# A change to a kernel

A Trainium2 kernel in raw Bass. Each change is traced through the code before it is run; then its result is given, and at the end why.

## The inputs

From the reference program:

~~~python
D_MODEL = 1024
BATCH = 1
SEQ = 256
DEPTH = 1
DEC_BATCH = 8
DEC_SEQ = 1
PAST_LEN = 2048
PAGE_SIZE = 128
RET_HEADS = 4
RET_DK = 128
RET_DV = 256
RET_QK_W = RET_HEADS * RET_DK
RET_V_W = RET_HEADS * RET_DV
RET_CHUNK = 128
ROPE_BASE = 10000.0
GDN_HEADS = 8
GDN_DK = 128
GDN_DV = 128
GDN_QK_W = GDN_HEADS * GDN_DK
GDN_V_W = GDN_HEADS * GDN_DV
GDN_CHUNK = 64
CONV_W = 4
CONV_CH = 2 * GDN_QK_W + GDN_V_W
IN_SPLITS = (RET_QK_W, RET_QK_W, RET_V_W, RET_V_W, CONV_CH, GDN_V_W, GDN_HEADS, GDN_HEADS, D_MODEL, D_MODEL)
IN_WIDTH = sum(IN_SPLITS)
N_EXPERTS = 32
TOP_K = 4
D_FF = D_MODEL
SWIGLU_LIMIT = 7.0
SWIGLU_ALPHA = 1.702
MOE_BLOCK = 128
NORM_EPS = 1e-6
kernel_name = "hybrid_retention_gdn_moe_step"
~~~

The reference program's inputs, by name, type and shape:

~~~text
x_prompt: float32 [1, 256, 1024]
x_sample: float32 [8, 1, 1024]
state_ret: float32 [1, 8, 4, 128, 256]
state_gdn: float32 [1, 8, 8, 128, 128]
state_conv: float32 [1, 8, 3, 3072]
attn_norm_w: float32 [1, 1024]
w_in: float32 [1, 1024, 9232]
conv_w: float32 [1, 4, 3072]
a_log: float32 [1, 8]
dt_bias: float32 [1, 8]
gdn_norm_w: float32 [1, 128]
w_branch_a: float32 [1, 1024, 1024]
w_branch_b: float32 [1, 1024, 1024]
w_out: float32 [1, 1024, 1024]
ffn_norm_w: float32 [1, 1024]
w_router: float32 [1, 1024, 32]
b_router: float32 [1, 32]
w_gate_up: float32 [1, 32, 1024, 2048]
b_gate_up: float32 [1, 32, 2048]
w_down: float32 [1, 32, 1024, 1024]
b_down: float32 [1, 32, 1024]
final_norm_w: float32 [1024]
~~~

## The kernel

This version passes the check below. Parts that the changes do not touch are left out, as marked.

~~~python
from contextlib import ExitStack
import numpy as np
import concourse.bass as bass
from concourse import mybir
ALU = mybir.AluOpType
ACT = mybir.ActivationFunctionType
F32 = mybir.dt.float32
U32 = mybir.dt.uint32
I32 = mybir.dt.int32
AX = mybir.AxisListType
P = 128
D = 1024
KT = D // P
NB, PAST = 8, 2048
TOK = 256 + NB
TILES = [(0, P), (1, P), (2, NB)]
RH, RDV = 4, 256
# ... lines 18 to 24 left out
NBASE = 16
PW = 2048
PREG = 73728
AB = 7168
# ... lines 29 to 34 stand in the diff
C_DM = C_LVL + 3 * P
C_TRIG = C_DM + RH * P
C_QDT = C_TRIG + 3 * 2 * 2 * 64
# ... lines 38 to 73 left out
def build_layer(nc, d, o):
    with ExitStack() as ctx:
        base = [-(-nc.sbuf_base // 32) * 32]
        def at(name, offset, shape, dt=F32):
            return nc.alloc_sbuf_tensor_at(name, shape, dt, offset=offset)
# ... lines 79 to 85 left out
        def sem(name):
            return ctx.enter_context(nc.semaphore(name))
        def bank(i):
            return ctx.enter_context(nc.psum_tensor(f"bank{i}", [P, 512], F32))
        wreg = base[0]
# ... lines 91 to 101 left out
        p0 = base[0]
# ... lines 103 to 105 left out
        xr0 = base[0]
        XT = new("XT", [P, KT, TOK])
        base[0] = xr0 + 12288
        ht0 = base[0]
        HT = new("HT", [P, KT, TOK])
        k0 = base[0]
        K = new("K", [P, C_NC])
        wn0 = base[0]
        base[0] += 4096
        ed0 = base[0]
        edges = new("edges", [P, CCH, 11])
        cw = new("cw", [P, CCH, 4])
        ss = new("ss", [P, 3])
        rs = new("rs", [P, 3])
        eps = new("eps", [P, 1])
# ... lines 121 to 180 left out
        def mnew(name, shape, dt=F32):
            n = 4
            for x in shape[1:]:
                n *= x
            t = at(name, mb[0], shape, dt)
            mb[0] += -(-n // 32) * 32
            assert mb[0] <= p0 + PREG, mb[0]
            return t
        hrow = mnew("hrow", [P, 3, D])
        Lg, gt, eq, sel, ex = [mnew(n, [P, 3, NE]) for n in ("Lg", "gt", "eq", "sel", "ex")]
        mx = mnew("mx", [P, 3, 8])
        red = mnew("red", [P, 3])
        Z = mnew("Z", [P, 3, NE])
        R0 = mnew("R0", [P, 3, NE])
        R = mnew("R", [P, 3, NM * NE])
        cnt = mnew("cnt", [1, NE])
        NX = NE * (NM - 1)
        xval, xpre, xev = [mnew(n, [1, NX]) for n in ("xval", "xpre", "xev")]
        xql, xel = mnew("xql", [1, NEXTRA]), mnew("xel", [1, NEXTRA])
        xqi, xei, xni = mnew("xqi", [1, NEXTRA], I32), mnew("xei", [1, NEXTRA], I32), mnew("xni", [1, 1], I32)
# ... lines 201 to 207 stand in the diff
        XwT = at("XwT", xw0, [P, KT, TOK])
        sqt = at("sqt", p0 + 32768, [P, 2, TOK])
        lgc = at("lgc", ct0, [64, TOK])
        bgb = mnew("bgb", [P, 2, 512])
        XC = 4
# ... lines 213 to 224 stand in the diff
                                   for n in ("base_in", "base_U", "base_T")]
        ident = K[:, C_ID:C_ID + P]
        ones = K[:, C_ONE:C_ONE + P]
        diag = K[:, C_DIAG:C_GAM].rearrange("p (b m) -> p b m", b=NB)
        def quad(b, n=P):
            return b[:, 0:4 * n].rearrange("p (j n) -> p j n", j=4)
        def bc(ap, n, axis=2):
            a = ap.unsqueeze(axis)
# ... lines 233 to 240 stand in the diff
        class Order:
            def __init__(self, s, names):
                self.s, self.names, self.n = s, names, 0
# ... lines 244 to 250 left out
            def wait(self, eng, name):
                eng.wait_ge(self.s, self.value(name))
        s_const, s_sums, s_wn, s_tables = sem("s_const"), sem("s_sums"), sem("s_wn"), sem("s_tables")
# ... lines 254 to 280 left out
        DV = Order(sem("gdn_dve"), ["GB", "kd", "D.0", "min.0", "D.1", "min.1"] + [f"nk{q}" for q in range(4)]
# ... lines 282 to 301 left out
                   + ["od", "oqd", "lnd", "rrd"])
        PS = Order(sem("gds_pool"), ["qmg", "kmg", "qkp", "vm0", "vm1"])
        s_bw = [sem(f"s_bw{u}") for u in range(2)]
# ... lines 305 to 327 stand in the diff
            with eng.If(many > 0):
                with eng.Fori(0, NEXTRA) as j:
                    with eng.If(j < many):
                        body(j, j + NE)
        def chain(eng, s):
            n = [0]
            def link(ins):
                n[0] += 1
                ins.then_inc(s, 1)
                eng.wait_ge(s, n[0])
# ... lines 338 to 341 left out
        def _(sp):
# ... lines 343 to 352 left out
            sp.dma_start(prm[:, 0, :], d["a_log"].broadcast_to([P, GH])).then_inc(s_prm, 16)
            sp.dma_start(prm[:, 1, :], d["dt_bias"].broadcast_to([P, GH])).then_inc(s_prm, 16)
# ... lines 355 to 368 left out
            for b in range(KT):
                rows = slice(NBASE * b, NBASE * b + NBASE)
# ... lines 371 to 383 left out
            for f, g in ((T, base_T), (U, base_U)):
                for b in range(KT):
                    rows = slice(NBASE * b, NBASE * b + NBASE)
# ... lines 387 to 408 left out
            sp.dma_start(br[:, :], d["b_router"].broadcast_to([P, NE])).then_inc(s_wr, 16)
# ... lines 410 to 434 left out
                    sp.wait_ge(s_bt, 4 * r - 4)
                load_branch(r)
            def expert(table, e):
# ... lines 438 to 490 stand in the diff
        def _(pe):
            pe.wait_ge(s_const, 16)
            for c in (0, 2, 1):
                r = TILES[c][1]
                pe.wait_ge(s_x[c], 16)
                for k in range(KT):
                    if c < 2:
                        f = 256 * (k % 2) + P * c
                        t = pe.transpose(B[2 + k // 2][:, f:f + P], xtok[:, c, P * k:P * k + P], ident)
# ... lines 500 to 658 left out
            def turned(name, c, banks, first):
# ... lines 660 to 916 left out
            def score(m):
# ... lines 918 to 920 left out
                pe.matmul(B[2][0:32, 0:TOK], wr[:, m, :], XwT[:, m, :], start=(m == 0), stop=(m == KT - 1))
                pe.wait_ge(s_sqt, m + 1)
                pe.matmul(B[2][32:64, 0:TOK], K[:, C_ONE:C_ONE + 32], sqt[:, m % 2, :], start=(m == 0),
                          stop=(m == KT - 1)).then_inc(s_lg, 1)
            parts = [(c, g) for c in range(3) for g in range(2)]
            hbanks = [B[3], B[4], B[5], B[6], B[7], B[0]]
            def to_tokens(c, g, src, bank, done):
                r = TILES[c][1]
                for j in range(4):
                    t = pe.transpose(bank[0:r, P * j:P * j + P], src[:, 4 * g + j, P * c:P * c + r], ident)
                t.then_inc(done, 1)
            def normed_rows(n):
# ... lines 933 to 940 stand in the diff
                    score(m - 1)
            normed_rows(0)
# ... lines 943 to 946 left out
            for c, r in TILES:
# ... lines 948 to 951 left out
            for n in range(4):
                residual_rows(n)
            pe.wait_ge(s_sel, 1)
            for c, r in TILES:
# ... lines 956 to 960 left out
            for c, r in TILES:
# ... lines 962 to 964 left out
            def added(n):
                after(pe, m_acc, 3, n)
# ... lines 967 to 972 stand in the diff
                                      start=(c == 0), stop=(c == 2))
                t.then_inc(m_gx, 1)
            def turn_x(b):
                after(pe, m_gxev, 1, b, 1)
                after(pe, m_txev, 1, b)
                for j in range(4):
                    t = pe.transpose(B[4][:, P * j:P * j + P], xg[:, P * j:P * j + P], ident)
                t.then_inc(m_tx, 1)
# ... lines 981 to 1086 stand in the diff
                turn_x(b)
# ... lines 1088 to 1096 stand in the diff
            act.sem_inc(s_raw, 2)
            act.sem_inc(s_pfA, 2)
            act.dma_start(K[:, C_ID:C_ID + P], d["consts"][:, C_ID:C_ID + P]).then_inc(s_const, 16)
            act.dma_start(cwr[0:4 * CCH, :], d["conv_w"][0].rearrange("i (c p) -> (i c) p", p=P)).then_inc(s_cwr, 16)
            for i, n in enumerate(("attn_norm_w", "ffn_norm_w")):
# ... lines 1102 to 1105 left out
            for c in range(2):
                act.wait_ge(s_x[c], 16)
                nc.scalar.activation(sqx[:, :], xtok[:, c, :], ACT.Square, accum_out=ss[:, c:c + 1]).then_inc(s_ss, 1)
                act.wait_ge(s_ss, c + 1)
            act.wait_ge(s_ss2, 1)
            nc.scalar.activation(rs[:, :], ss[:, :], ACT.Sqrt, bias=eps[:, :], scale=1.0 / D).then_inc(s_rs, 1)
# ... lines 1112 to 1115 left out
            def raw_out(first, last):
                for t in range(first, last):
# ... lines 1118 to 1120 left out
                    nc.scalar.copy(edges[:, BLOCKS[t], :], B[t % 2][:, 253:264]).then_inc(s_raw, 1)
            raw_out(0, 1)
            act.wait_ge(s_ab, 1)
            nc.scalar.copy(abp[:, :], B[6][:, 0:TOK]).then_inc(s_abp, 1)
# ... lines 1125 to 1127 left out
            nc.scalar.activation(gt2[:, :, :], gt1[:, :, :], ACT.Exp, scale=-1.0).then_inc(s_ga, 1)
            nc.scalar.activation(prm[:, 0, :], prm[:, 0, :], ACT.Exp).then_inc(s_ga, 1)
            act.wait_ge(s_ga, 2)
            nc.scalar.activation(gt2[:, :, :], gt2[:, :, :], ACT.Ln, bias=K[:, C_ONE:C_ONE + 1]).then_inc(s_ga, 1)
# ... lines 1132 to 1228 left out
            def norm_roots(c):
                for i in range(2):
                    MS.wait(act, f"n{i}.{c}")
                    AS.did(nc.scalar.activation(half(chunk_of(2, c), i), quad(B[2 + i]), ACT.Ln, bias=eps[:, :],
                                                scale=1.0 / P), f"ln{i}.{c}")
# ... lines 1234 to 1301 left out
            for m in range(KT):
                act.wait_ge(s_ob, m + 1)
                after(act, s_lg, 1, m - 1)
                nc.scalar.activation(sqt[:, m % 2, :], XT[:, m, :], ACT.Square).then_inc(s_sqt, 1)
            act.wait_ge(s_lg, KT)
            nc.scalar.copy(lgc[:, :], B[2][0:64, 0:TOK]).then_inc(s_lgc, 1)
            act.wait_ge(s_lt, 1)
            for first, last, r in ((0, 2, P), (2, 3, NB)):
                sums = B[1][0:r, 0:192].rearrange("p (c n) -> p c n", c=3)[:, first:last, 32:33]
                nc.scalar.activation(rs[0:r, first:last].unsqueeze(2), sums, ACT.Sqrt, bias=eps[0:r, :], scale=1.0 / D
                                     ).then_inc(s_rs, 1)
            parts = [(c, g) for c in range(3) for g in range(2)]
            hbanks = [B[3], B[4], B[5], B[6], B[7], B[0]]
            act.wait_ge(s_rt, 1)
            for n, (c, g) in enumerate(parts):
                r = TILES[c][1]
# ... lines 1318 to 1330 stand in the diff
                after(act, m_gx, 1, b, 1)
                after(act, m_tx, 1, b)
# ... lines 1333 to 1339 stand in the diff
                after(act, m_act, 1, b)
# ... lines 1341 to 1375 stand in the diff
                rows_out(b)
                x_out(b)
                sigmoid(b)
                act_out(b)
# ... lines 1380 to 1392 stand in the diff
            g = nc.gpsimd
            def level_mask(lv, c, dst):
                PL.did(g.tensor_tensor(dst, Gb[:, c, GH:2 * GH, :], bc(K[:, C_LVL + P * (lv - 4):C_LVL + P * (lv - 3)], GH, 1),
# ... lines 1396 to 1459 left out
            for c in range(2):
                pool.wait_ge(s_rot, c + 1)
                g.tensor_tensor(kdr[:, c, :, :], qkr[:, c, 512:D].rearrange("p (h n) -> p h n", h=RH),
                                K[:, C_KD:C_KD + RH].unsqueeze(2).broadcast_to([P, RH, P]), ALU.mult).then_inc(s_kdr, 1)
# ... lines 1464 to 1470 left out
            def bias(b):
                after(pool, m_bgu, 16, b, 16)
                after(pool, m_b2, 1, b)
                pool.sem_inc(m_go)
                g.partition_broadcast(bgb[:, :, :].rearrange("p t n -> p (t n)"),
                                      bgu[:, 1, :, :].rearrange("o t n -> o (t n)")).then_inc(m_bh, 1)
                after(pool, m_bh, 1, b, 1)
                pool.sem_inc(m_go)
                g.partition_broadcast(bgb[0:64, :, :].rearrange("p t n -> p (t n)"),
                                      bgu[:, 0, :, :].rearrange("o t n -> o (t n)"), channels=64).then_inc(m_bb, 1)
# ... lines 1481 to 1484 left out
        def _(dve):
            link = chain(dve, dve_chain)
            v = nc.vector
            dve.sem_inc(s_cv, 2)
            dve.sem_inc(s_pfD, 2)
# ... lines 1490 to 1492 left out
            v.memset(ss[:, :], 1.0).then_inc(s_init, 1)
            dve.wait_ge(s_x[2], 16)
            link(v.tensor_tensor(sqx2[:, :], xtok[0:NB, 2, :], xtok[0:NB, 2, :], ALU.mult))
            v.tensor_reduce(ss[0:NB, 2:3], sqx2[:, :], AX.X, ALU.add).then_inc(s_ss2, 1)
            dve.wait_ge(s_tr, 1)
            v.tensor_copy(XT[:, :, 2 * P:TOK], B[6][:, 0:KT * NB].rearrange("p (k b) -> p k b", k=KT)).then_inc(s_xd, 1)
# ... lines 1499 to 1584 left out
            for c in range(2):
                DT = Gb[:, c, 0:GH, :]
                DV.did(v.tensor_tensor(DT, DT, bc(GBc[:, c, 0:GH], P, 2), ALU.subtract), f"D.{c}")
                DV.wait(dve, f"D.{c}")
# ... lines 1589 to 1691 left out
            for n, f, first in (("k", k4, 0), ("v", v4, 2 * P)):
                MS.wait(dve, "v")
                for j in range(4):
                    rows = slice(32 * j, 32 * j + NB)
# ... lines 1696 to 1704 left out
            for j in range(4):
                rows = slice(32 * j, 32 * j + NB)
# ... lines 1707 to 1745 left out
            def rotary():
# ... lines 1747 to 1750 left out
                for c in range(2):
                    for qk in range(2):
                        src, dst = [f[:, c, 512 * qk:512 * qk + 512].rearrange("p (h e n) -> p h e n", h=RH, e=2)
# ... lines 1754 to 1779 left out
                v.tensor_tensor(rq2[:, :, 1, :], rt[:, 2, 0:2], rt[:, 3, 0:2], ALU.add).then_inc(s_rot, 1)
# ... lines 1781 to 1833 left out
            def branch_out(m):
                dve.wait_ge(s_bt, m + 1)
                f = (gbT if m < KT else gaT)[:, m % KT, :]
                v.tensor_tensor(f, f, B[m % 2][:, 0:TOK], ALU.mult).then_inc(s_mul, 1)
                if m >= KT:
                    dve.wait_ge(s_mul, m + 1)
                    v.tensor_tensor(HT[:, m % KT, :], gbT[:, m % KT, :], f, ALU.add).then_inc(s_mix, 1)
# ... lines 1841 to 1845 left out
            for m in range(KT):
                dve.wait_ge(s_bt, 2 * KT + m + 1)
                v.tensor_tensor(XT[:, m, :], XT[:, m, :], B[m % 2][:, 0:TOK], ALU.add).then_inc(s_ob, 1)
                dve.wait_ge(s_ob, m + 1)
                v.tensor_scalar(XwT[:, m, :], XT[:, m, :], nw[:, 1, m:m + 1], None, ALU.mult).then_inc(s_xw, 1)
            dve.wait_ge(s_wr, 32)
            dve.wait_ge(s_rs, 3)
            v.reciprocal(rs[:, :], rs[:, :]).then_inc(s_rt, 1)
# ... lines 1854 to 1873 left out
            v.tensor_tensor(sel[:, :, :], gt[:, :, :], eq[:, :, :], ALU.add).then_inc(s_sel, 1)
# ... lines 1875 to 1877 left out
            link(v.tensor_reduce(red[:, :], ex[:, :, :], AX.X, ALU.add))
            link(v.reciprocal(red[:, :], red[:, :]))
            v.tensor_tensor(Z[:, :, :], ex[:, :, :], bc(red[:, :], NE, 2), ALU.mult).then_inc(s_zg, 1)
            dve.wait_ge(s_pos, 1)
            for c, r in TILES:
                t = v.scalar_tensor_tensor(R0[0:r, c, :], B[2][0:r, NE * c:NE * c + NE], 999.0, sel[0:r, c, :],
                                           ALU.add, ALU.mult)
            t.then_inc(s_tab, 1)
            dve.wait_ge(s_tab, 1)
            for c, r in TILES:
# ... lines 1888 to 1893 stand in the diff
                for m in range(NM):
                    t = v.tensor_scalar(R[0:r, c, NE * m:NE * m + NE], R0[0:r, c, :], -1000.0 - SLOTS * m, None,
                                        ALU.add)
            t.then_inc(s_tab, 1)
            dve.wait_ge(s_tab, 3)
            def extras():
# ... lines 1900 to 1902 left out
                link(v.tensor_tensor_scan(xpre[:, :], xev[:, :], xval[:, :], 0.0, ALU.mult, ALU.add))
                v.tensor_copy(xni[:, :], xpre[:, NX - 1:NX])
                for m in range(1, NM):
                    t = v.tensor_scalar(xev[:, NE * (m - 1):NE * m], K[0:1, C_QV:C_QV + NE], -float(NE), None, ALU.add)
# ... lines 1907 to 1920 left out
            def onehot(b, q):
                after(dve, m_gx, 1, b)
                for c, r in TILES:
                    t = v.tensor_scalar(O[0:r, c, :], K[0:r, C_SLOT:C_SLOT + SLOTS], scalar_of(R, r, c, q), None,
                                        ALU.is_equal)
                t.then_inc(m_O, 1)
            def weighted(b, q, e):
                after(dve, m_tc, 1, b)
                for c, r in TILES:
                    t = v.tensor_scalar(Ow[0:r, c, :], K[0:r, C_SLOT:C_SLOT + P], scalar_of(R, r, c, q),
# ... lines 1931 to 1937 stand in the diff
                v.tensor_tensor(lin[:, :], B[1][:, :], bgb[:, 1, :], ALU.add).then_inc(m_b2, 1)
                after(dve, m_b1, 1, b, 1)
                v.tensor_scalar(glu[:, :], glu[:, :], 7.0, None, ALU.min).then_inc(m_glu, 1)
                after(dve, m_b2, 1, b, 1)
                v.tensor_scalar(lin[:, :], lin[:, :], 7.0, -7.0, ALU.min, ALU.max).then_inc(m_lin, 1)
                after(dve, m_lin, 1, b, 1)
                after(dve, m_glu, 1, b, 1)
                v.scalar_tensor_tensor(lin[:, :], lin[:, :], 1.0, glu[:, :], ALU.add, ALU.mult).then_inc(m_lin2, 1)
                after(dve, m_lin2, 1, b, 1)
# ... lines 1947 to 1975 stand in the diff
                e = dve.value_load(xei[0:1, bass.ds(j, 1)], min_val=0, max_val=NE - 1)
                onehot(b, q)
                activate(b)
                weighted(b, q, e)
                accumulate(b + 1)
                after(dve, m_acc, 3, b, 6)
# ... lines 1982 to 1994 stand in the diff
_OUTS = [(1, 256, 1024), (8, 1, 1024), (1, 1, 4, 128, 256), (1, 1, 8, 128, 128), (1, 1, 3, 3072),
         (1, 8, 4, 128, 256), (1, 8, 8, 128, 128), (1, 8, 3, 3072)]
def kernel(**inputs):
# ... lines 1998 to 2001 left out
    for name in _INS + ["consts"]:
        a = np.ascontiguousarray(constants() if name == "consts" else inputs[name])
        arrays[f"in_{name}"] = a
        d[name] = nc.dram_tensor(f"in_{name}", a.shape, mybir.dt.from_np(a.dtype), kind="ExternalInput").ap()
    for i, shape in enumerate(_OUTS):
# ... lines 2007 to 2010 left out
~~~

## The check

Each version is built for the chip and then run in the instruction-level simulator with its race detector on. The run must end, and the outputs must be finite and agree with the reference within bounds. A version can fail by a data race, a semaphore race, a deadlock, NaN or inf, wrong values, a read of memory that it has not written, or a refusal by the build. The simulator fills memory that was never written with NaN and refuses most reads of bytes that still belong to an earlier tile. The race detector takes semaphore waits and drains, with what follows from them, as order. Queue order serves between TensorE's matmuls and transposes, except in the row-tile case below; on another engine it does not order a compute instruction's write after an earlier compute instruction's read, whatever the distance. It also counts as data races, when nothing orders them, two engines on one PSUM bank and 32-partition quadrant, reads included; two matmuls from different row tiles of one tiling mode into one bank and quadrant; and two Pool instructions in which different Q7 cores both read or both write the same 16 partitions, the cores being counted from each operand's start partition. A wait on an engine's compute instruction covers its earlier compute instructions. Most reads of SBUF or PSUM bytes last written under another tensor's name are refused, padding included.

## Change 1, to the kernel above

~~~diff
--- before.py
+++ after.py
@@ -29,6 +29,14 @@
 NE, TOPK, SLOTS = 32, 4, 64
 NM = -(-TOK // SLOTS)
 NEXTRA = (TOK * TOPK - NE) // SLOTS
+CHUNKS = [("gate_up", 0, k) for k in range(KT)]
+for b in range(1, NE):
+    CHUNKS += ([("gate_up", b, k) for k in range(4)] + [("down", b - 1, k) for k in range(2)]
+               + [("gate_up", b, k) for k in range(4, 6)] + [("down", b - 1, k) for k in range(2, 4)]
+               + [("gate_up", b, k) for k in range(6, 8)])
+CHUNKS += [("down", NE - 1, k) for k in range(4)]
+PLACE = {c: i for i, c in enumerate(CHUNKS)}
+RING = 16
 LOGG = [float(np.log1p(-np.exp2(np.float32(-5.0 - h)))) for h in range(RH)]
 C_ID, C_INC, C_ONE, C_D4 = 0, P, 2 * P, 3 * P
 C_LVL = C_D4 + 32
@@ -201,7 +209,7 @@
         O = mnew("O", [P, 3, SLOTS])
         Ow = mnew("Ow", [P, 3, P])
         ct0 = mb[0]
-        CT = mnew("CT", [P, TOK])
+        CT = mnew("CT", [P, 2 * P + 32])
         xw0 = mb[0]
         xg, glu, lin, xT = [mnew(n, [P, 512]) for n in ("xg", "glu", "lin", "xT")]
         mb[0] += 256
@@ -213,12 +221,13 @@
         xcmp, xtmp = [at(n, xr0 + 2048 * i, [1, XC, NX]) for i, n in enumerate(("xcmp", "xtmp"))]
         WN = at("WN", xr0, [P, D])
         wr, br = at("wr", wn0, [P, KT, NE]), at("br", wn0 + 1024, [P, NE])
-        X, Xd = at("X", ht0, [P, 2, D]), at("Xd", wn0, [NB, D])
+        X = at("X", ht0, [P, 2, D])
+        Xd, WNd, hd = [at(n, wn0 + 1024 * i, [P, 256]) for i, n in enumerate(("Xd", "WNd", "hd"))]
         bd = mnew("bd", [NE, D])
-        bgu, ZT = at("bgu", xr0 + 4096, [1, 2, 2, 512]), at("ZT", ed0, [NE, TOK])
+        bgu, ZT = at("bgu", xr0 + 4096, [1, 2, 2, 512]), at("ZT", ed0, [NE, 2 * P + 32])
         sg, ac, acT, yb = [at(n, k0 + 4 * C_LVL + 2048 * i, [P, 512]) for i, n in enumerate(("sg", "ac", "acT", "yb"))]
-        gus = [at(f"gus{k}", wreg + 8192 * k, [P, 2 * D]) for k in range(KT)]
-        dns = [at(f"dns{k}", (wreg + 65536 if k < 4 else p0 - 32768) + 8192 * k, [P, 2, D]) for k in range(KT)]
+        ring = [at(f"ring{k}", (wreg + 65536 + 8192 * k, wreg + 32768 + 8192 * (k - 4), p0 + 8192 * (k - 8),
+                                wreg + 8192 * (k - 12))[k // 4], [P, 2 * D]) for k in range(RING)]
         B = [bank(i) for i in range(8)]
         gates_out = nc.dram_tensor("gates_out", (2, 2 * GH, P), F32, kind="Internal").ap()
         base_in, base_U, base_T = [nc.dram_tensor(n, (KT, 2 * GH, NBASE, NBASE), F32, kind="Internal").ap()
@@ -233,8 +242,8 @@
             shape = list(a.shape)
             shape[axis] = n
             return a.broadcast_to(shape)
-        def residual(c, r, first=0, last=D):
-            return X[0:r, c, first:last] if c < 2 else Xd[0:r, first:last]
+        def half_rows(f):
+            return f.rearrange("p (a n) -> p a n", a=2)
         def half(f, i):
             return f[:, 4 * i:4 * i + 4, :]
         inc = K[:, C_INC:C_INC + P]
@@ -305,23 +314,36 @@
         s_bt, s_bev, s_mul, s_ob, s_wr = sem("s_bt"), sem("s_bev"), sem("s_mul"), sem("s_ob"), sem("s_wr")
         s_mix, s_xw, s_sqt, s_lgc, s_lt, s_rt = [sem(n) for n in ("s_mix", "s_xw", "s_sqt", "s_lgc", "s_lt", "s_rt")]
         s_hr, s_hrev, s_xa, s_xaev = sem("s_hr"), sem("s_hrev"), sem("s_xa"), sem("s_xaev")
-        s_fss, s_frs, s_h = sem("s_fss"), sem("s_frs"), sem("s_h")
+        s_fss, s_frs, s_h, s_fsum, s_xz = [sem(n) for n in ("s_fss", "s_frs", "s_h", "s_fsum", "s_xz")]
         s_lg, s_ex, s_exd, s_sel, s_pos, s_tab, s_ext, s_bdn = [sem(n) for n in (
             "s_lg", "s_ex", "s_exd", "s_sel", "s_pos", "s_tab", "s_ext", "s_bdn")]
         s_last, m_bh, m_go, m_end = sem("s_last"), sem("m_bh"), sem("m_go"), sem("m_end")
         s_zg, s_zt, s_ztev = sem("s_zg"), sem("s_zt"), sem("s_ztev")
-        m_wgu = [sem(f"m_wgu{k}") for k in range(KT)]
-        m_wd = [sem(f"m_wd{k}") for k in range(KT)]
-        (m_bgu, m_bb, m_O, m_Ow, m_gx, m_gxev, m_tx, m_txev, m_guc, m_gu, m_b1, m_b2, m_glu, m_lin, m_lin2, m_sig,
-         m_act, m_ta, m_taev, m_dc, m_d, m_yev, m_tc, m_tcev, m_cb, m_acc) = [sem(n) for n in (
-             "m_bgu", "m_bb", "m_O", "m_Ow", "m_gx", "m_gxev", "m_tx", "m_txev", "m_guc", "m_gu", "m_b1", "m_b2",
-             "m_glu", "m_lin", "m_lin2", "m_sig", "m_act", "m_ta", "m_taev", "m_dc", "m_d", "m_yev", "m_tc", "m_tcev",
-             "m_cb", "m_acc")]
+        m_w = [sem(f"m_w{k}") for k in range(RING)]
+        m_use = sem("m_use")
+        (m_bgu, m_bb, m_O, m_Ow, m_gx, m_gxev, m_tx, m_txev, m_b1, m_b2, m_glu, m_lin, m_lin2, m_sig,
+         m_act, m_ta, m_taev, m_yev, m_tc, m_tcev, m_cb, m_acc) = [sem(n) for n in (
+             "m_bgu", "m_bb", "m_O", "m_Ow", "m_gx", "m_gxev", "m_tx", "m_txev", "m_b1", "m_b2",
+             "m_glu", "m_lin", "m_lin2", "m_sig", "m_act", "m_ta", "m_taev", "m_yev", "m_tc", "m_tcev", "m_cb", "m_acc")]
         s_fin = sem("s_fin")
         def after(eng, s, per, b, plus=0):
             if isinstance(b, int) and b * per + plus <= 0:
                 return
             eng.wait_ge(s, b * per + plus)
+        def arrived(eng, kind, b, k):
+            if isinstance(b, int):
+                i = PLACE[kind, b, k]
+                eng.wait_ge(m_w[i % RING], 16 * (i // RING + 1))
+                return ring[i % RING]
+            i = k if kind == "gate_up" else KT + k
+            after(eng, m_w[i], 16, b, 16 * (NE * 12 // RING + 1 - NE))
+            return ring[i]
+        def used(eng, kind, b):
+            if isinstance(b, int):
+                if b >= 0:
+                    eng.wait_ge(m_use, PLACE[kind, b, KT - 1 if kind == "gate_up" else 3] + 1)
+                return
+            after(eng, m_use, 12, b, KT if kind == "gate_up" else 12)
         def extra_blocks(eng, body):
             eng.wait_ge(s_ext, 2)
             many = eng.value_load(xni[0:1, 0:1], min_val=0, max_val=NEXTRA)
@@ -438,53 +460,62 @@
                 if isinstance(e, int):
                     return table[0][e]
                 return table[0][bass.ds(e, 1)].rearrange("a n m -> (a n) m")
-            def load_gate_up(b, e, ks=range(KT)):
-                for k in ks:
-                    after(sp, m_guc, KT, b, k + 1 - KT)
-                    sp.dma_start(gus[k][:, :], expert(d["w_gate_up"], e)[P * k:P * k + P, :]).then_inc(m_wgu[k], 16)
+            def load_chunk(kind, e, k, slot):
+                if kind == "gate_up":
+                    sp.dma_start(ring[slot][:, :], expert(d["w_gate_up"], e)[P * k:P * k + P, :]).then_inc(m_w[slot], 16)
+                else:
+                    sp.dma_start(half_rows(ring[slot][:, :]), expert(d["w_down"], e)[2 * P * k:2 * P * k + 2 * P, :].rearrange(
+                        "(a p) n -> p a n", p=P)).then_inc(m_w[slot], 16)
             def load_bias(b, e):
                 after(sp, m_bb, 1, b)
                 sp.dma_start(bgu[:, :, :, :], d["b_gate_up"][0][bass.ds(e, 1), :].rearrange(
                     "o (t g n) -> o g t n", t=2, g=2)).then_inc(m_bgu, 16)
-            def load_down(b, e, u, freed):
-                for k in range(KT // 2):
-                    if freed is not None:
-                        sp.wait_ge(m_dc, freed + k + 1)
-                    sp.dma_start(dns[4 * u + k][:, :, :], expert(d["w_down"], e)[2 * P * k:2 * P * k + 2 * P, :].rearrange(
-                        "(a p) n -> p a n", p=P)).then_inc(m_wd[4 * u + k], 16)
-            load_down(0, 0, 0, None)
+            def load_next(first, last):
+                for i in range(first, last):
+                    kind, b, k = CHUNKS[i]
+                    if i >= RING:
+                        sp.wait_ge(m_use, i - RING + 1)
+                    load_chunk(kind, b, k, i % RING)
+                    if i >= RING + 2 and kind == "gate_up" and k == 3:
+                        load_bias(b, b)
+                    elif i == RING + 1:
+                        load_bias(1, 1)
+            load_next(0, 4)
             sp.wait_ge(s_bt, 16)
             load_branch(5)
             sp.wait_ge(s_retout, 80)
-            load_gate_up(0, 0, range(4, 8))
-            load_down(1, 1, 1, None)
+            load_next(4, 12)
             sp.wait_ge(s_mix, 8)
             sp.dma_start(bd[:, :], d["b_down"][0]).then_inc(s_bdn, 16)
             sp.wait_ge(s_bt, 20)
-            load_gate_up(0, 0, range(2))
+            load_next(12, 14)
             sp.wait_ge(s_bt, 24)
-            load_gate_up(0, 0, range(2, 4))
-            sp.wait_ge(s_xa, 6)
+            load_next(14, 16)
+            sp.wait_ge(s_xa, 5)
             load_bias(0, 0)
-            for b in range(1, NE):
-                load_gate_up(b, b)
-                load_bias(b, b)
-                if b >= 2:
-                    load_down(b, b, b % 2, 4 * b - 8)
+            load_next(RING, len(CHUNKS))
             sp.wait_ge(s_ext, 2)
-            sp.dma_start(WN[:, :], d["final_norm_w"].rearrange("(a n) -> a n", a=1).broadcast_to([P, D])
-                         ).then_inc(s_wn, 16)
+            fw = d["final_norm_w"].rearrange("(a n) -> a n", a=1)
+            sp.dma_start(WN[:, :], fw.broadcast_to([P, D])).then_inc(s_wn, 16)
+            for j in range(4):
+                sp.dma_start(WNd[32 * j:32 * j + 32, :], fw[:, 256 * j:256 * j + 256].broadcast_to([32, 256])).then_inc(s_wn, 16)
             def extra(j, b):
                 e = sp.value_load(xei[0:1, bass.ds(j, 1)], min_val=0, max_val=NE - 1)
-                load_gate_up(b, e)
+                after(sp, m_use, 12, b)
+                for k in range(KT):
+                    load_chunk("gate_up", e, k, k)
                 load_bias(b, e)
-                load_down(b, e, 0, b * 4 - 4)
+                for k in range(4):
+                    load_chunk("down", e, k, KT + k)
             extra_blocks(sp, extra)
-            for c, r in TILES:
+            for c in range(2):
                 sp.wait_ge(s_h, c + 1)
-                dst = o[0][0][P * c:P * c + P, :] if c < 2 else o[1].rearrange("b l n -> (b l) n")
-                sp.dma_start(dst, hrow[0:r, c, :]).then_inc(s_fin, 16)
-            sp.wait_ge(s_fin, 48)
+                sp.dma_start(o[0][0][P * c:P * c + P, :], hrow[:, c, :]).then_inc(s_fin, 16)
+            ys = o[1].rearrange("b l n -> (b l) n")
+            sp.wait_ge(s_h, 3)
+            for j in range(4):
+                sp.dma_start(ys[:, 256 * j:256 * j + 256], hd[32 * j:32 * j + NB, :]).then_inc(s_fin, 16)
+            sp.wait_ge(s_fin, 96)
             sp.wait_ge(s_gdnout, 16)
             sp.wait_ge(s_retout, 80)
         @block.tensor
@@ -933,8 +964,14 @@
                 pe.wait_ge(s_ob, 7)
                 to_tokens(*parts[n], XwT, hbanks[n], s_hr)
             def residual_rows(n):
-                pe.wait_ge(s_hrev, n + 1 if n < 4 else 6)
+                pe.wait_ge(s_hrev, n + 1)
                 to_tokens(*parts[n], XT, hbanks[n], s_xa)
+            def residual_decode():
+                pe.wait_ge(s_hrev, 5)
+                for k in range(KT):
+                    j, f = k // 2, P * (k % 2)
+                    t = pe.matmul(B[7][32 * j:32 * j + NB, f:f + P], XT[:, k, 2 * P:TOK], ident, start=True, stop=True)
+                t.then_inc(s_xa, 1)
             for m in range(KT):
                 out_block(m)
                 if m:
@@ -967,6 +1004,8 @@
             def gather(b):
                 after(pe, m_O, 1, b, 1)
                 after(pe, m_gxev, 1, b)
+                if not isinstance(b, int) or b >= 2:
+                    added(b if isinstance(b, int) else b + 1)
                 for c, r in TILES:
                     for g in range(2):
                         t = pe.matmul(B[3][64 * g:64 * g + 64, :], O[0:r, c, :], hrow[0:r, c, 512 * g:512 * g + 512],
@@ -981,106 +1020,118 @@
             def block_of(f, k):
                 first = P * (k % 4) + 64 * (k // 4)
                 return f[:, first:first + 64]
-            def gate_up(b):
-                after(pe, m_txev, 1, b, 1)
-                after(pe, m_b2, 1, b)
-                for k in range(KT):
-                    after(pe, m_wgu[k], 16, b, 16)
+            def gate_up(b, ks=range(KT)):
+                if ks[0] == 0:
+                    after(pe, m_txev, 1, b, 1)
+                    after(pe, m_b2, 1, b)
+                for k in ks:
+                    w = arrived(pe, "gate_up", b, k)
                     for part in range(2):
                         for g in range(2):
                             t = pe.matmul(B[part][64 * g:64 * g + 64, :], block_of(xT, k),
-                                          gus[k][:, D * part + 512 * g:D * part + 512 * g + 512],
+                                          w[:, D * part + 512 * g:D * part + 512 * g + 512],
                                           start=(k == 0), stop=(k == KT - 1))
-                    t.then_inc(m_guc, 1)
+                    t.then_inc(m_use, 1)
             def turn_act(b):
                 after(pe, m_act, 1, b, 1)
                 after(pe, m_taev, 1, b)
                 for j in range(4):
                     t = pe.transpose(B[5][:, P * j:P * j + P], ac[:, P * j:P * j + P], ident)
                 t.then_inc(m_ta, 1)
-            def down(b, u, loads):
-                after(pe, m_taev, 1, b, 1)
-                after(pe, m_yev, 1, b)
-                for k in range(KT):
-                    if k % 2 == 0:
-                        pe.wait_ge(m_wd[4 * u + k // 2], loads)
-                    for g in range(2):
-                        t = pe.matmul(B[2][64 * g:64 * g + 64, :], block_of(acT, k),
-                                      dns[4 * u + k // 2][:, k % 2, 512 * g:512 * g + 512],
-                                      start=(k == 0), stop=(k == KT - 1))
-                    if k % 2:
-                        t.then_inc(m_dc, 1)
+            def down(b, ks=range(4)):
+                if ks[0] == 0:
+                    after(pe, m_taev, 1, b, 1)
+                    after(pe, m_yev, 1, b)
+                    added(b + 1)
+                for k in ks:
+                    w = arrived(pe, "down", b, k)
+                    for a in range(2):
+                        for g in range(2):
+                            t = pe.matmul(B[2][64 * g:64 * g + 64, :], block_of(acT, 2 * k + a),
+                                          w[:, D * a + 512 * g:D * a + 512 * g + 512],
+                                          start=(k == 0 and a == 0), stop=(k == 3 and a == 1))
+                    t.then_inc(m_use, 1)
             def turn_c(b):
                 after(pe, m_Ow, 1, b, 1)
                 after(pe, m_tcev, 1, b)
+                added(b + 1)
                 for c, r in TILES:
                     t = pe.transpose(B[6][:, P * c:P * c + r], Ow[0:r, c, :], K[0:r, C_ID:C_ID + r])
                 t.then_inc(m_tc, 1)
-            homes = ((B[6], B[7]), (B[5], B[3]), (B[0], B[1]))
-            def combine(b, turned, gathered, activated):
+            homes = ((B[6], B[7]), (B[2], B[3]))
+            def combine(b, gathered):
                 after(pe, m_tcev, 1, b, 1)
                 after(pe, m_yev, 1, b, 1)
-                for c, r in TILES:
+                added(b + 1)
+                for c in range(2):
                     if c == 1:
-                        after(pe, m_taev, 1, turned, 1)
                         after(pe, m_gxev, 1, gathered, 1)
-                        after(pe, m_b2, 1, activated, 1)
                     for g in range(2):
-                        t = pe.matmul(homes[c][g][0:r, :], CT[64 * g:64 * g + 64, P * c:P * c + r],
+                        t = pe.matmul(homes[c][g][:, :], CT[64 * g:64 * g + 64, P * c:P * c + P],
                                       yb[64 * g:64 * g + 64, :], start=True, stop=True)
                     t.then_inc(m_cb, 1)
+                after(pe, m_txev, 1, gathered, 1)
+                for j in range(4):
+                    g, f = j // 2, 256 * (j % 2)
+                    t = pe.matmul(B[4][32 * j:32 * j + 32, 0:256], CT[64 * g:64 * g + 64, 2 * P:2 * P + 32],
+                                  yb[64 * g:64 * g + 64, f:f + 256], start=True, stop=True)
+                t.then_inc(m_cb, 1)
             def biases():
                 pe.wait_ge(s_ztev, 1)
                 pe.wait_ge(s_bdn, 16)
-                for c, r in TILES:
+                for c in range(2):
                     if c == 1:
-                        pe.wait_ge(m_taev, 1)
-                        pe.wait_ge(m_gxev, 3)
-                    elif c == 2:
-                        pe.wait_ge(m_b2, 2)
+                        pe.wait_ge(m_gxev, 2)
                     for g in range(2):
-                        t = pe.matmul(homes[c][g][0:r, :], ZT[:, P * c:P * c + r], bd[:, 512 * g:512 * g + 512],
+                        t = pe.matmul(homes[c][g][:, :], ZT[:, P * c:P * c + P], bd[:, 512 * g:512 * g + 512],
                                       start=True, stop=True)
                     t.then_inc(m_cb, 1)
+                pe.wait_ge(m_txev, 2)
+                for j in range(4):
+                    t = pe.matmul(B[4][32 * j:32 * j + 32, 0:256], ZT[:, 2 * P:2 * P + 32], bd[:, 256 * j:256 * j + 256],
+                                  start=True, stop=True)
+                t.then_inc(m_cb, 1)
             pe.wait_ge(s_xaev, 1)
             gather(0)
             pe.wait_ge(s_xaev, 2)
             turn_x(0)
-            for n in range(4, 6):
-                residual_rows(n)
+            pe.wait_ge(s_hrev, 6)
+            pe.wait_ge(s_tab, 2)
+            gate_up(0, range(0, 2))
+            residual_decode()
             pe.wait_ge(s_xaev, 4)
             pe.wait_ge(s_zg, 1)
             for c, r in TILES:
                 t = pe.transpose(B[6][0:NE, P * c:P * c + r], Z[0:r, c, :], K[0:r, C_ID:C_ID + r])
             t.then_inc(s_zt, 1)
+            gate_up(0, range(2, 5))
             gather(1)
-            pe.wait_ge(s_xaev, 6)
-            pe.wait_ge(s_tab, 2)
-            gate_up(0)
+            gate_up(0, range(5, 7))
             turn_x(1)
+            gate_up(0, range(7, 8))
             for b in range(1, NE):
-                added(b - 1)
-                gate_up(b)
+                if b >= 2:
+                    combine(b - 2, b)
+                else:
+                    biases()
+                gate_up(b, range(0, 2))
                 turn_act(b - 1)
-                if b >= 2:
-                    turn_c(b - 2)
+                gate_up(b, range(2, 4))
+                down(b - 1, range(0, 2))
+                gate_up(b, range(4, 6))
+                down(b - 1, range(2, 4))
                 if b + 1 < NE:
                     gather(b + 1)
-                if b >= 2:
-                    combine(b - 2, b - 1, min(b + 1, NE - 1), b)
-                else:
-                    biases()
+                gate_up(b, range(6, 7))
                 if b + 1 < NE:
                     turn_x(b + 1)
-                down(b - 1, (b - 1) % 2, 16 * ((b - 1) // 2) + 16)
-            added(NE - 1)
+                turn_c(b - 1)
+                gate_up(b, range(7, 8))
+            combine(NE - 2, NE - 1)
             turn_act(NE - 1)
-            turn_c(NE - 2)
-            combine(NE - 2, NE - 1, NE - 1, NE - 1)
-            down(NE - 1, 1, 16 * (NE // 2))
-            added(NE)
+            down(NE - 1)
             turn_c(NE - 1)
-            combine(NE - 1, NE - 1, NE - 1, NE - 1)
+            combine(NE - 1, NE - 1)
             def extra(j, b):
                 added(b + 1)
                 gather(b)
@@ -1088,9 +1139,13 @@
                 gate_up(b)
                 turn_act(b)
                 turn_c(b)
-                down(b, 0, j * 16 + (16 * (NE // 2) + 16))
-                combine(b, b, b, b)
+                down(b)
+                combine(b, b)
             extra_blocks(pe, extra)
+            pe.wait_ge(s_fss, 3)
+            for j in range(4):
+                t = pe.matmul(B[0][32 * j:32 * j + 32, 0:1], K[:, C_D4:C_D4 + 32], ss[:, 2:3], start=True, stop=True)
+            t.then_inc(s_fsum, 1)
         @block.scalar
         def _(act):
             link = chain(act, act_chain)
@@ -1318,13 +1373,10 @@
                 act.wait_ge(s_hr, n + 1)
                 nc.scalar.activation(hrow[0:r, c, 512 * g:512 * g + 512], hbanks[n][0:r, :], ACT.Copy,
                                      scale=rs[0:r, c:c + 1]).then_inc(s_hrev, 1)
-            def residual_out(first, last):
-                for n in range(first, last):
-                    c, g = parts[n]
-                    act.wait_ge(s_xa, n + 1)
-                    nc.scalar.copy(residual(c, TILES[c][1], 512 * g, 512 * g + 512), hbanks[n][0:TILES[c][1], :]
-                                   ).then_inc(s_xaev, 1)
-            residual_out(0, 4)
+            for n in range(4):
+                c, g = parts[n]
+                act.wait_ge(s_xa, n + 1)
+                nc.scalar.copy(X[:, c, 512 * g:512 * g + 512], hbanks[n][:, :]).then_inc(s_xaev, 1)
             act.wait_ge(s_exd, 1)
             nc.scalar.activation(ex[:, :, :], ex[:, :, :], ACT.Exp).then_inc(s_ex, 1)
             def rows_out(b):
@@ -1333,7 +1385,7 @@
                 nc.scalar.copy(xg[:, :], B[3][:, :]).then_inc(m_gxev, 1)
             def x_out(b):
                 after(act, m_tx, 1, b, 1)
-                after(act, m_guc, KT, b)
+                used(act, "gate_up", b - 1)
                 nc.scalar.copy(xT[:, :], B[4][:, :]).then_inc(m_txev, 1)
             def sigmoid(b):
                 after(act, m_glu, 1, b, 1)
@@ -1341,35 +1393,38 @@
                 nc.scalar.activation(sg[:, :], glu[:, :], ACT.Sigmoid, scale=1.702).then_inc(m_sig, 1)
             def act_out(b):
                 after(act, m_ta, 1, b, 1)
-                after(act, m_dc, KT // 2, b)
+                used(act, "down", b - 1)
                 nc.scalar.copy(acT[:, :], B[5][:, :]).then_inc(m_taev, 1)
             def c_out(b):
                 after(act, m_tc, 1, b, 1)
                 after(act, m_cb, 3, b, 3)
-                nc.scalar.copy(CT[:, :], B[6][:, 0:TOK]).then_inc(m_tcev, 1)
+                nc.scalar.copy(CT[:, 0:TOK], B[6][:, 0:TOK]).then_inc(m_tcev, 1)
             def y_out(b):
-                after(act, m_dc, KT // 2, b, KT // 2)
+                used(act, "down", b)
                 after(act, m_cb, 3, b, 3)
                 nc.scalar.copy(yb[:, :], B[2][:, :]).then_inc(m_yev, 1)
             rows_out(0)
             x_out(0)
-            residual_out(4, 6)
+            act.wait_ge(s_xa, 5)
+            act.wait_ge(s_xz, 1)
+            for j in range(4):
+                rows = slice(32 * j, 32 * j + NB)
+                t = nc.scalar.copy(Xd[rows, :], B[7][rows, 0:256])
+            t.then_inc(s_xaev, 1)
             act.wait_ge(s_zt, 1)
-            nc.scalar.copy(ZT[:, :], B[6][0:NE, 0:TOK]).then_inc(s_ztev, 1)
+            nc.scalar.copy(ZT[:, 0:TOK], B[6][0:NE, 0:TOK]).then_inc(s_ztev, 1)
             rows_out(1)
-            sigmoid(0)
-            x_out(1)
             for b in range(1, NE):
+                x_out(b)
+                sigmoid(b - 1)
                 act_out(b - 1)
-                if b >= 2:
-                    c_out(b - 2)
-                sigmoid(b)
+                y_out(b - 1)
                 if b + 1 < NE:
                     rows_out(b + 1)
-                    x_out(b + 1)
-                y_out(b - 1)
+                c_out(b - 1)
+            sigmoid(NE - 1)
             act_out(NE - 1)
-            c_out(NE - 2)
+            nc.scalar.activation(rs[:, 0:1], eps[:, :], ACT.Sqrt)
             y_out(NE - 1)
             c_out(NE - 1)
             def extra(j, b):
@@ -1380,13 +1435,15 @@
                 c_out(b)
                 y_out(b)
             extra_blocks(act, extra)
-            for c, r in TILES:
-                act.wait_ge(s_last, c + 1)
-                nc.scalar.activation(hrow[0:r, c, :], residual(c, r), ACT.Square,
-                                     accum_out=ss[0:r, c:c + 1]).then_inc(s_fss, 1)
-                act.wait_ge(s_fss, 1 + c)
+            act.wait_ge(s_last, 1)
+            nc.scalar.activation(hd[:, :], Xd[:, :], ACT.Square, accum_out=ss[:, 2:3]).then_inc(s_fss, 1)
+            for c in range(2):
+                nc.scalar.activation(hrow[:, c, :], X[:, c, :], ACT.Square, accum_out=ss[:, c:c + 1]).then_inc(s_fss, 1)
+                act.wait_ge(s_fss, c + 2)
                 nc.scalar.activation(rs[:, c:c + 1], ss[:, c:c + 1], ACT.Sqrt, bias=eps[:, :], scale=1.0 / D
                                      ).then_inc(s_frs, 1)
+            act.wait_ge(s_fsum, 1)
+            nc.scalar.activation(rs[:, 2:3], B[0][:, 0:1], ACT.Sqrt, bias=eps[:, :], scale=1.0 / D).then_inc(s_frs, 1)
         @block.gpsimd
         def _(pool):
             link = chain(pool, pool_chain)
@@ -1888,6 +1945,9 @@
                 t = v.tensor_scalar(O[0:r, c, :], K[0:r, C_SLOT:C_SLOT + SLOTS], R0[0:r, c, 0:1], -1000.0,
                                     ALU.subtract, ALU.is_equal)
             t.then_inc(m_O, 1)
+            v.memset(CT[:, TOK:2 * P + 32], 0.0)
+            v.memset(ZT[:, TOK:2 * P + 32], 0.0)
+            v.memset(Xd[:, :], 0.0).then_inc(s_xz, 1)
             dve.wait_ge(s_pos, 2)
             v.tensor_copy(cnt[:, :], B[1][0:1, 0:NE]).then_inc(s_tab, 1)
             for c, r in TILES:
@@ -1931,7 +1991,7 @@
                                         scalar_of(Z, r, c, e), ALU.is_equal, ALU.mult)
                 t.then_inc(m_Ow, 1)
             def activate(b):
-                after(dve, m_guc, KT, b, KT)
+                used(dve, "gate_up", b)
                 after(dve, m_bb, 1, b, 1)
                 after(dve, m_act, 1, b)
                 v.tensor_tensor(glu[:, :], B[0][:, :], bgb[:, 0, :], ALU.add).then_inc(m_b1, 1)
@@ -1947,29 +2007,30 @@
                 after(dve, m_sig, 1, b, 1)
                 after(dve, m_ta, 1, b)
                 v.tensor_tensor(ac[:, :], lin[:, :], sg[:, :], ALU.mult).then_inc(m_act, 1)
-            homes = ((B[6], B[7]), (B[5], B[3]), (B[0], B[1]))
+            homes = ((B[6], B[7]), (B[2], B[3]))
             def accumulate(n):
-                for c, r in TILES:
+                for c in range(2):
                     after(dve, m_cb, 3, n, c + 1)
                     after(dve, m_acc, 3, n)
                     for g in range(2):
-                        f = residual(c, r, 512 * g, 512 * g + 512)
-                        t = v.tensor_tensor(f, f, homes[c][g][0:r, :], ALU.add)
+                        f = X[:, c, 512 * g:512 * g + 512]
+                        t = v.tensor_tensor(f, f, homes[c][g][:, :], ALU.add)
                     t.then_inc(m_acc, 1)
+                after(dve, m_cb, 3, n, 3)
+                v.tensor_tensor(Xd[:, :], Xd[:, :], B[4][:, 0:256], ALU.add).then_inc(m_acc, 1)
             onehot(1, 1)
             activate(0)
-            dve.wait_ge(s_xaev, 6)
-            onehot(2, 2)
+            dve.wait_ge(s_xaev, 5)
             for b in range(1, NE):
-                activate(b)
-                if b + 2 < NE:
-                    onehot(b + 2, b + 2)
                 accumulate(b - 1)
+                if b + 1 < NE:
+                    onehot(b + 1, b + 1)
                 weighted(b - 1, b - 1, b - 1)
                 if b == 2:
                     extras()
+                activate(b)
+            accumulate(NE - 1)
             weighted(NE - 1, NE - 1, NE - 1)
-            accumulate(NE - 1)
             accumulate(NE)
             def extra(j, b):
                 q = dve.value_load(xqi[0:1, bass.ds(j, 1)], min_val=NE, max_val=NE * NM - 1)
@@ -1982,13 +2043,16 @@
                 dve.sem_inc(m_end)
             dve.wait_ge(m_acc, 3 * NE + 3)
             extra_blocks(dve, extra)
-            dve.sem_inc(s_last, 3)
-            dve.wait_ge(s_wn, 16)
-            for c, r in TILES:
+            dve.sem_inc(s_last, 1)
+            dve.wait_ge(s_wn, 80)
+            for c in range(2):
                 dve.wait_ge(s_frs, 1 + c)
-                link(v.reciprocal(rs[0:r, c:c + 1], rs[0:r, c:c + 1]))
-                v.scalar_tensor_tensor(hrow[0:r, c, :], residual(c, r), rs[0:r, c:c + 1], WN[0:r, :],
-                                       ALU.mult, ALU.mult).then_inc(s_h, 1)
+                link(v.reciprocal(rs[:, c:c + 1], rs[:, c:c + 1]))
+                v.scalar_tensor_tensor(hrow[:, c, :], X[:, c, :], rs[:, c:c + 1], WN[:, :], ALU.mult, ALU.mult
+                                       ).then_inc(s_h, 1)
+            dve.wait_ge(s_frs, 3)
+            link(v.reciprocal(rs[:, 2:3], rs[:, 2:3]))
+            v.scalar_tensor_tensor(hd[:, :], Xd[:, :], rs[:, 2:3], WNd[:, :], ALU.mult, ALU.mult).then_inc(s_h, 1)
 _INS = ["x_prompt", "x_sample", "state_ret", "state_gdn", "state_conv", "attn_norm_w", "w_in", "conv_w", "a_log",
         "dt_bias", "gdn_norm_w", "w_branch_a", "w_branch_b", "w_out", "ffn_norm_w", "w_router", "b_router",
         "w_gate_up", "b_gate_up", "w_down", "b_down", "final_norm_w"]
~~~

### Trace

1. Hunks in order.
   - Constants: `CHUNKS`, `PLACE`, `RING = 16`.
   - Memory: `CT` grows to 288 columns. `Xd`, `WNd`, `hd` are [P, 256] at wn0. `ZT` has 288 columns at ed0. `ring` replaces `gus`/`dns`.
   - Helpers: `half_rows` replaces `residual`.
   - Semaphores: `s_fsum`, `s_xz`, `m_w`, `m_use` in; `m_guc`, `m_gu`, `m_dc`, `m_d`, `m_wgu`, `m_wd`, `m_cb` regrouped; `arrived` and `used` added.
   - SP: `load_chunk`, `load_next`, new bias points, WNd loads, split decode store.
   - PE: `residual_decode` into B[7]; `gather` gains an `added` wait; gate_up/down by sub-range; `homes` is B[6], B[7], B[2], B[3]; the decode combine goes to B[4]; loop reordered; final column sum in B[0].
   - ACT: residual copies, loop order, final norm. DVE: memsets with `s_xz`, accumulate, loop order, final norm.

2. Ring order. Block 0 has chunks 0..7; each b adds 12; the last down adds 4: 8 + 31*12 + 4 = 384. For b = 1: gate_up 0-3 at 8..11, down(0) 0-1 at 12, 13, gate_up 4-5 at 14, 15, down(0) 2-3 at 16, 17, gate_up 6-7 at 18, 19. The PE loop issues 0-1, 2-3, down 0-1, 4-5, down 2-3, 6, 7, so `m_use` counts in PLACE order. In the extras, `16 * (NE * 12 // RING + 1 - NE)` = 16*(-7), so b = 32 gives 400 = 16*25 after 24 main loads per slot. That agrees.

3. Ring space. Slots 0-3 are at wreg+65536 (old dns 0-3), 4-7 at wreg+32768 (old gus 4-7), 8-11 at p0 (old dns 4-7, since p0-32768+8192*4 = p0), 12-15 at wreg (old gus 0-3). `load_next(0, 4)`, `(4, 12)`, `(12, 14)`, `(14, 16)` follow the same waits as the old loads of those bytes. Nothing new is overwritten.

4. Space of `CT` and `ZT`. `CT` grows from 1056 to 1152 bytes, so mb grows by 96. The printed mnew calls now sum to 39072; the limit is p0+73728, so the build fails only if mb began above p0+34656, and it began no higher than p0+34752 for the earlier version. Its start is in a left-out line. If it is p0+32768, where `sqt` sits, the end is 71840 and it fits. `ZT` reaches 96 bytes past `edges` (24*11*4 = 1056) into `cw`, whose convolution use lies far earlier.

5. Are the tails and the padded `Xd` rows written under their names? `v.memset(CT[:, TOK:2 * P + 32], 0.0)`, the same on `ZT`, and `v.memset(Xd[:, :], 0.0).then_inc(s_xz, 1)`. ACT waits `s_xz` before copying `Xd`, then signals `s_ztev` and `m_tcev`, on which PE waits. Covered.

6. Is `residual_decode` legal? XT[:, k, 256:264] against ident gives 8 rows at 32j, 128 columns; k = 2j and 2j+1 share a quadrant. The Trainium skill's PSUM page says a start clears bits, not data, so the second start leaves the first half's values. B[7] was drained at `s_hrev` 5. The B[4] matmuls put each j in its own quadrant, so row tiles 0 and 64 never share one there.

7. Start of PE. gate_up(0, 0..1) needs `m_txev` 1 and `s_tab` 2; ACT's x_out(0) precedes its wait on `s_xa` 5, and `s_tab` 2 is the cnt copy. SP waits `s_xa` 5 only after 16 chunks are loaded. gather(1) has b = 1, below the `b >= 2` test, and needs `m_O` 2 and `m_gxev` 1. turn_x(1) needs `m_gxev` 2. All are reachable.

8. Iteration b = 1 on PE. `biases()` waits `s_ztev`, `m_gxev` 2 and `m_txev` 2 (ACT's x_out(1), after `m_use` 8), and makes m_cb = 3. DVE's accumulate(0) then takes m_cb 1, 2, 3 and brings m_acc to 3: two increments from the c loop, one from `Xd`. gate_up(1, 0..1), turn_act(0) after DVE's activate(0), gate_up(1, 2..3) follow. down(0) calls `added(b + 1)` = added(1), m_acc >= 3: met. gate_up(1, 4..5) and down(0, 2..3) bring m_use to 18.

9. Next on PE is `gather(b + 1)` = gather(2). The new lines are `if not isinstance(b, int) or b >= 2:` and `added(b if isinstance(b, int) else b + 1)`. Is the count right? With b = 2 this is added(2), and `after(pe, m_acc, 3, n)` waits for m_acc >= 6. Six needs accumulate(1) as well as accumulate(0).

10. Who makes accumulate(1) possible? Its first wait is `after(dve, m_cb, 3, n, c + 1)`, m_cb >= 4. m_cb stands at 3 after `biases()`. The fourth increment comes from `combine(b - 2, b)` with b = 2, at the top of PE's iteration 2, behind gather(2) in the same queue. DVE also stops earlier: activate(1) does `used(dve, "gate_up", 1)`, m_use >= 20, while PE holds at 18. The groups before the extras number 33 (`3 * NE + 3` = 99), three each, and beyond accumulate(0)'s three no printed line ahead of accumulate(1) supplies another m_acc increment.

11. Does another path lift it? The wait is only on m_acc; ACT reaches rows_out(2), which waits m_gx 3 from gather(2). SP waits on m_use. In general gather(b+1) in iteration b asks for 3(b+1) while accumulate(b) depends on iteration b+1. The hold is unconditional at the first trip.

12. Remaining places, briefly. The other `added` calls, down(b-1) and turn_c(b-1), ask for 3b in iteration b, which accumulate(b-1) in that iteration gives. The final norm uses s_fss 1, 2, 3 against waits 2 and 3, s_wn 16 + 64 = 80, and s_fin 96; these counts agree. The content of `C_D4` is set in left-out lines.

13. Weighing. The build looks acceptable, and no unordered access shows before PE reaches gather(2). There PE waits for m_acc 6, DVE waits for m_use 20, ACT waits for m_gx 3 and SP waits for m_use. This holds on every schedule, so the run should stop in a deadlock in the first expert iteration. A hidden space limit or an early race is much less likely to come first.

Verdict before the run: it deadlocks (chance of passing: 3 in 100).

### Result

The version deadlocked.

~~~text
DeadlockException: Deadlock detected!
simulate(): machine quiescent with 40 timeline(s) still parked — deadlock:
  Core 0: DVE waits for PE, PE waits for DVE.
  The program has branches, so an instruction said to be still to come may never run.
  Core 0: DVE is stuck at I-9053 (EventSemaphore, just before kernel.py:1997): m_use (Sem230) is 18 and must be >= 20. PE I-3358 (Matmult, kernel.py:1031) would add 1, but comes 9 instructions after I-3348, w
~~~

## Trying a fix

Step 10 has the fault: DVE waits in `activate(1)` for `m_use` 20 against 18; PE's missing increment, I-3358, lies behind I-3348, likely `gather(2)`'s wait, where the message is cut. `gather` must ask for the preceding group, 3 rather than 6 here.

~~~diff
--- before.py
+++ after.py
@@ -1006,5 +1006,5 @@
                 after(pe, m_gxev, 1, b)
                 if not isinstance(b, int) or b >= 2:
-                    added(b if isinstance(b, int) else b + 1)
+                    added(b - 1 if isinstance(b, int) else b + 1)
                 for c, r in TILES:
                     for g in range(2):
~~~

`gather(b + 1)` in iteration b now asks for `m_acc` 3b, which `accumulate(b - 1)` supplies after the combine at that iteration's top. That covers the last DVE read of B[3]; `rows_out` covers the ACT read through `m_gxev`. The extras keep their count. Recounted waits close through `accumulate(NE)`, 99. The remaining risk is a later race or wrong values, for instance in the final decode sum, whose `C_D4` is unprinted. Chance of passing: 88 in 100.

The patched version passed the check.

The pass confirms that gather(2) no longer holds the loop and that no further fault stops the check; the patched version was not run on a chip. It cures the fault and gives up only the impossible order. In the expert loop `down(b - 1, range(0, 2))` already asks for the same count, and `extra` calls `added(b + 1)` just before its `gather(b)`, so by the printed waits deleting the wait would also do (not run). In the forecast, "the combine at that iteration's top" is `biases()` when b = 1. The diff does print the offset `C_D4`; what is left out is the content of its columns.

## Why change 1 failed

The rule comes from the code: a wait must not need an increment that only later work of its own queue enables. Before the change, `added(b - 1)` at the top of each iteration from b = 2 on asked for accumulate(b - 2), the last reader of B[3] then, because the combine stood after the gather.

A chip would be harmed: its engines wait on the same semaphores, so it would hang (not run).

The trace in hindsight. Steps 8 to 10 decided it and hold. Step 1 calls regrouped six names, four semaphores and two lists of them, that the change removes; of that list only `m_cb` stays. Step 12 leaves out combine's `added(b + 1)`, which in iteration b asks for 3(b - 1) and is met, and the call at the head of `extra`, whose first count, 99, accumulate(NE) gives. Step 4 rested on the unseen start of mb; the run reached the simulator, so the build found room. Step 12 left `C_D4` open; the patched version, which leaves it alone, settles that for the check. Step 11's wait of SP on m_use is consistent with the message, which does not name it. No second fault showed.

To carry over. When a wait is added or moved, or the work around it is reordered, work out which increments its count needs (for a bank, those of the group that last used it), and check that the awaited count does not need work queued later on the waiting engine.
